# A change to a kernel

A Trainium2 kernel in raw Bass. Each change is traced through the code before it is run; then its result is given, and at the end why.

## The inputs

From the reference program:

~~~python
D_MODEL = 1024
BATCH = 1
SEQ = 1024
DEPTH = 2
GRID_W = 64
CTX_LEN = 256
HEAD_DIM = 64
NA_HEADS = 6
NA_WIN_ROWS = 8
NA_WIN_COLS = 16
GQA_HEADS = 6
GQA_KV_HEADS = 2
Q_BLOCK = 128
ROPE_THETA = 10000.0
HG_HEADS = 4
HG_CHUNK = 64
LB_FLOOR = 1e-30
WA = NA_HEADS * HEAD_DIM
WB = GQA_HEADS * HEAD_DIM
WKV = GQA_KV_HEADS * HEAD_DIM
WC = HG_HEADS * HEAD_DIM
MIX_WIDTH = WA + WB + WC
COL_LAYOUT = (('a_k', WA), ('a_v', WA), ('b_k', WKV), ('b_v', WKV), ('c_f', WC), ('c_b', WC), ('c_i', WC),
              ('a_q', WA), ('b_q', WB), ('c_q', WC), ('c_g', WC))
KEY_SIDE_COLS = 2 * WA + 2 * WKV + 3 * WC
IN_COLS = KEY_SIDE_COLS + WA + WB + 2 * WC
D_FF = 2816
CONV_W = 3
N_MOD = 6
DEEPNORM_ALPHA = (2.0 * DEPTH) ** 0.25
DEEPNORM_BETA = (8.0 * DEPTH) ** -0.25
LN_EPS = 1e-6
RMS_EPS = 1e-6
kernel_name = 'hybrid_natten_gqa_hgrn2_dit_block'
_drawn_inputs = setup_inputs
def setup_inputs(seed: int = 0) -> dict:
    key = jax.random.key(seed)
    ks = jax.random.split(key, 21)
    def nrm(k, shape, scale):
        return jax.random.normal(k, shape, jnp.float32) * scale
    D = D_MODEL
    return {
        'x': nrm(ks[0], (BATCH, SEQ, D), 1.0),
        'c': nrm(ks[1], (BATCH, D), 1.0),
        'ctx': nrm(ks[2], (BATCH, CTX_LEN, D), 1.0),
        'c_ctx': nrm(ks[3], (D,), 1.0),
        'w_ada': nrm(ks[4], (DEPTH, D, N_MOD * D), 0.5 * D ** -0.5),
        'b_ada': nrm(ks[5], (DEPTH, N_MOD * D), 0.02),
        'w_in': nrm(ks[6], (DEPTH, D, IN_COLS), D ** -0.5),
        'w_out': nrm(ks[7], (DEPTH, MIX_WIDTH, D), DEEPNORM_BETA * MIX_WIDTH ** -0.5),
        'na_rpb': nrm(ks[8], (DEPTH, NA_HEADS, 2 * NA_WIN_ROWS - 1, 2 * NA_WIN_COLS - 1), 0.1),
        'q_norm': 1.0 + nrm(ks[9], (DEPTH, HEAD_DIM), 0.02),
        'k_norm': 1.0 + nrm(ks[10], (DEPTH, HEAD_DIM), 0.02),
        'hg_lower_bound': 1.0 + nrm(ks[11], (DEPTH, 2, WC), 0.1),
        'hg_norm': 1.0 + nrm(ks[12], (DEPTH, HEAD_DIM), 0.02),
        'ln1_g': 1.0 + nrm(ks[13], (DEPTH, D), 0.02),
        'ln1_b': nrm(ks[14], (DEPTH, D), 0.02),
        'w_up': nrm(ks[15], (DEPTH, D, 2 * D_FF), D ** -0.5),
        'conv_w': nrm(ks[16], (DEPTH, CONV_W, 2 * D_FF), CONV_W ** -0.5),
        'conv_b': nrm(ks[17], (DEPTH, 2 * D_FF), 0.02),
        'w_down': nrm(ks[18], (DEPTH, D_FF, D), DEEPNORM_BETA * D_FF ** -0.5),
        'ln2_g': 1.0 + nrm(ks[19], (DEPTH, D), 0.02),
        'ln2_b': nrm(ks[20], (DEPTH, D), 0.02),
    }
def setup_inputs(seed=0):
    import zlib
    import numpy as np
    out = dict(_drawn_inputs(seed))
    spreads = {}
    factors = {'ctx': 6.899,
     'c_ctx': 3.063,
     'b_ada': 5.545,
     'na_rpb': 64.0,
     'q_norm': 23.527,
     'k_norm': 21.982,
     'hg_lower_bound': 8.0,
     'hg_norm': 51.434,
     'conv_b': 8.0}
    for name, (base, spread) in spreads.items():
        noise = np.random.default_rng([zlib.crc32(name.encode()), seed]).standard_normal(out[name].shape)
        drawn = base * np.exp(spread * noise) if base else spread * noise
        out[name] = jnp.asarray(drawn.astype(out[name].dtype))
    for name, factor in factors.items():
        out[name] = (out[name] * factor).astype(out[name].dtype)
    return out
~~~

## The kernel

This version passes the check below. Parts that the changes do not touch are left out, as marked.

~~~python
from contextlib import ExitStack
from functools import partial
import concourse.bass as bass
from concourse import mybir
P = 128
D = 1024
KT = D // P
LAT, CTX = 1024, 256
T = LAT + CTX
NT, NTL = T // P, LAT // P
DEPTH = 2
GRID_W, ROWS = 64, LAT // 64
# ... lines 13 to 15 left out
D_FF = 2816
FT = D_FF // P
NPAIR = FT // 2
N_MOD = 6
MODS = N_MOD * KT
# ... lines 21 to 35 left out
    first, last = max(p - 1, 0), min(p + 1, NTL - 1)
# ... lines 37 to 52 left out
C_PARTS = [(f"{x}{j}", COL["c_" + x] + P * j) for x in "fbqig" for j in range(2)]
# ... lines 54 to 67 left out
def q_tiles(l):
    return NT if l < DEPTH - 1 else NTL
# ... lines 70 to 76 left out
    for p, (first, many) in enumerate(stat_groups(nq)):
        if first <= i < first + many:
            return 4 * (i - first) + p
def pieces(nq):
    return [(0, 512, 0), (512, 512, 0)] + [(1024, 256, 1)] * (nq == NT)
# ... lines 82 to 88 left out
class Signal:
    def __init__(self, sem):
        self.sem, self.n = sem, 0
    def on(self, instruction, by=1):
        instruction.then_inc(self.sem, by)
        self.n += by
        return self.sem, self.n
# ... lines 96 to 108 left out
class Plan:
    def __init__(self):
        self.use, self.tile, self.tiles, self.tile_last, self.turn = {}, {}, [], [], {}
# ... lines 112 to 114 left out
        for l in range(DEPTH):
# ... lines 116 to 148 left out
            for i in range(NPAIR + 1):
                if i < NPAIR:
                    for f in (2 * i, 2 * i + 1):
                        for half in range(2):
# ... lines 153 to 163 stand in the diff
        else:
            self.slot("B", l, name, what)
    def broadcasts(self, st, many):
        for n in range(many):
# ... lines 168 to 172 left out
    def slot(self, *key):
        assert key not in self.use, key
        self.use[key] = len(self.use)
    def gemm(self, tile, *uses):
        self.tile[tile] = len(self.tiles)
        self.tiles.append(tile)
        for key in uses:
            if in_third(*key):
                self.third[key] = len(self.third)
# ... lines 182 to 187 stand in the diff
            e["stat"].append(("h", 0, i))
            e["xh"].append(("h", 0, i))
        for l in range(DEPTH):
# ... lines 191 to 205 left out
def spread(row):
    return bass.AP(tensor=row.tensor, offset=row.offset, ap=[[0, P], *row.ap])
def build(nc, x, c, ctx, c_ctx, w_ada, b_ada, w_in, w_out, na_rpb, q_norm, k_norm, hg_lower_bound, hg_norm,
          ln1_g, ln1_b, w_up, conv_w, conv_b, w_down, ln2_g, ln2_b,
          identity, reverse_columns, rotate_halves, swap_heads, head_means, level_masks, rope_cos, rope_sin, window_mask, out, dump=None):
    plan = Plan()
# ... lines 212 to 214 left out
    def nth(kind, *key):
        return ordinal[kind][key]
    with ExitStack() as stack:
# ... lines 218 to 220 left out
        psum = stack.enter_context(nc.psum_tensor("psum", [P, 8, 512], F32))
        top = [0]
        def place(name, shape, offset, dtype=F32):
            size = mybir.dt.size(dtype)
            for n in shape:
                size *= n
            assert offset + size <= ARENA, (name, offset + size)
            top[0] = max(top[0], offset + size)
            return nc.alloc_sbuf_tensor_at(name, [P, *shape], dtype, offset=ARENA_AT + offset)
        H, O, W = 0, 8 * KT * T, 12 * KT * T
# ... lines 231 to 235 left out
        y_chan = place("y_chan", [KT, T], O)
        w_raw = place("w_raw", [2, 3, KT * P], W)[:, :, 0]
        w_split = place("w_split", [2, 3, KT * P], W, F32R)
        w_hi, w_lo = w_split[:, :, 1], w_split[:, :, 2]
# ... lines 240 to 247 left out
        ident = keep("ident", [P])
# ... lines 249 to 253 left out
        mods = keep("mods", [DEPTH, MODS, 2])
# ... lines 255 to 273 left out
        def g(name, shape, at_float, dtype=F32):
            return place(name, shape, G + 4 * at_float, dtype)
# ... lines 276 to 285 left out
            j += sum(len(late_tiles(m)) - N_EARLY[m] for m in range(l)) - N_EARLY[l]
            return ada_late[:, j % 3], f"late_landed{j % 3}", 16 * (j // 3 + 1)
        n_xh = g("n_xh", [2, D], 2 * D)
# ... lines 289 to 299 stand in the diff
        sq = g("sq", [2, T], 8 * T)
        r_b = g("r_b", [T], 0)
        rank_rows = g("rank_rows", [T], T, F32R)
# ... lines 303 to 372 left out
        def both_halves(acc, second, many, rows_=slice(0, P)):
            a = acc[rows_]
            return bass.AP(tensor=a.tensor, offset=a.offset, ap=[list(a.ap[0]), [second, 2], [1, many]])
        f_hi = g("f_hi", [2, 2, T], 0, F32R)
        f_lo = g("f_lo", [2, 2, T], 4 * T, F32R)
# ... lines 378 to 382 left out
        for name in (
            "const_landed", "rows_landed", "cond_zeroed", "cond_ready", "fold_ready", "mods_rows", "mods_full", "rows_turned", "vec_ready",
# ... lines 385 to 391 stand in the diff
            "cols_ready", "rank_hi", "x1b_full", "x1b_taken", "corr_full0", "corr_full1", "corr_taken0", "corr_taken1", "hk_hi", "hk_ready", "first_landed0", "first_landed1", "first_landed2", "first_landed3", "first_landed4", "first_landed5", "first_landed6", "first_landed7", "first_landed8", "first_landed9", "first_hi", "first_ready",
            "ln_landed", "mean_ready", "rstd_ready", "xh_ready",
            "x1_ready", "x1_stored0", "x1_stored1",
# ... lines 395 to 402 left out
        def full(*key):
            if key in plan.third:
                return s["full_third"], plan.third[key] + 1
            n = plan.use[key]
            return s[f"full{n % 2}"], n // 2 + 1
        def freed(*key):
            if key in plan.third:
                return s["freed_third"], plan.third[key] + 1
            n = plan.use[key]
            return s[f"freed{n % 2}"], n // 2 + 1
        def slot(*key):
            if key in plan.third or key[0] == "A" and key[3] == "vt":
# ... lines 415 to 420 stand in the diff
            if a >= LAT:
                return slot(*key[:3], 0)[:, T - LAT + a:T - LAT + b]
            return slot(*key)[:, a:b]
        def shared(l, pair):
            return ("Y", l, pair, 1) in plan.third and q_tiles(l) == NT
# ... lines 426 to 438 left out
        def before(*key):
            if key in plan.third:
                return s["freed_third"], plan.third[key]
            n = plan.use[key]
            return (s[f"freed{n % 2}"], n // 2) if n >= 2 else None
# ... lines 444 to 453 left out
        def modulations_of(st):
            l, which = STAGES[st]
            m, first = (l + 1, 0) if which else (l, 3 * KT)
            return mods[:, m, first:first + KT], mods[:, m, first + KT:first + 2 * KT]
        def groups(l):
            return GROUPS if q_tiles(l) == NT else GROUPS[:2]
# ... lines 460 to 466 stand in the diff
            return s["phase_end"], 3 * PHASE[key]
        def n_bias_loads(l, r):
            return sum(STRIP_W * len(bias_rects(head)) for head in range(6 * l + 2 * r + 2)) + (ROWS + STRIP_W) * (l + 1)
        def leave(eng, last, *key):
            eng.wait_ge(*last)
            eng.sem_inc(s["phase_end"], 1)
        def all_left(eng, *key):
            eng.wait_ge(s["phase_end"], 3 * (PHASE[key] + 1))
        def end_phase(eng, last, *key):
            eng.wait_ge(*last)
            eng.sem_inc(s["phase_end"], 1)
            eng.wait_ge(s["phase_end"], 3 * (PHASE[key] + 1))
        block = stack.enter_context(nc.Block())
        @block.sync
        def _(sp):
            def load_ada(n):
                src = w_ada[0].rearrange("(k p) n -> p k n", p=P)[:, :, 512 * n:512 * (n + 1)]
                sp.dma_start(ada[n][:], src).then_inc(s[f"ada_landed{n}"], 16)
            def load_first(i):
                src = x[0, P * i:P * i + P, :] if i < NTL else ctx[0, P * (i - NTL):P * (i - NTL) + P, :]
                sp.dma_start(x_first[i], src).then_inc(s[f"first_landed{i}"], 16)
            for n, tokens in enumerate((range(0, 3), range(3, 6), range(6, NT), ())):
# ... lines 489 to 491 left out
                if n == 1:
                    sp.dma_start(masks_in[:], level_masks).then_inc(s["masks_landed"], 16)
            def load_weights(n):
                kind, l, a, *b = plan.tiles[n]
                dst = w_raw[:, n % 2].rearrange("p (k n) -> p k n", k=2 if kind == "down" else KT)
                if n >= 2:
                    sp.wait_ge(s["w_ready"], n - 1)
                landed = s[f"w_landed{n % 2}"]
                if kind == "out":
                    cols = w_out[l][:, P * a:P * a + P]
                    for rows_, at_, first, end in ((slice(0, P), 0, 0, 3), (slice(0, HD), 384, 3, 6),
                                                   (slice(HD, P), 576, 3, 6), (slice(0, P), 768, 6, 8)):
                        many = (rows_.stop - rows_.start) * (end - first)
                        sp.dma_start(dst[rows_, first:end, :],
                                     cols[at_:at_ + many].rearrange("(k p) n -> p k n", k=end - first)).then_inc(landed, 16)
                    return
                if kind == "in" and a in ("q0", "q1", "q2"):
                    first = COL["b_q"] + HD * int(a[1])
                    for half in range(2):
                        src = w_in[l].rearrange("(k p) n -> p k n", p=P)[:, :, first + 192 * half:first + 192 * half + HD]
                        sp.dma_start(dst[:, :, HD * half:HD * half + HD], src).then_inc(landed, 16)
# ... lines 513 to 530 left out
            ln_in = Signal(s["ln_landed"])
# ... lines 532 to 534 left out
            def load_residual(l, m):
                cols = slice(P * m, P * m + P)
                if l == 0:
                    for src, first in ((x[0], 0), (ctx[0], NTL)):
                        many = src.shape[0] // P
# ... lines 540 to 543 left out
            for l in range(DEPTH):
                for r in range(3):
                    weights_up_to("in", l, COL["a_q"] + P * r)
                    sp.wait_ge(*phase_entered("A", l, r))
                    if r == 0:
                        for qr in range(ROWS):
                            row = ROWS - 1 - qr
                            at_ = 0 if row < ROWS // 2 else GRID_W // 2
# ... lines 552 to 558 left out
                        if l:
                            sp.wait_ge(s["hk_ready"], 2 * KT)
                            sp.wait_ge(s["r_stored"], 16 * KT)
# ... lines 562 to 569 left out
                sp.wait_ge(*phase_entered("B", l))
# ... lines 571 to 573 left out
                def load_late(j):
                    m, a = late_tiles(l)[j]
                    behind = j if j < N_EARLY[l] else j - 2 if j >= N_EARLY[l] + 3 else 0
                    if behind:
                        sp.wait_ge(s["late_used"], first_late + behind)
# ... lines 579 to 582 left out
                sp.wait_ge(*phase_entered("C", l))
# ... lines 584 to 589 left out
                sp.wait_ge(*full("C", l, C_PARTS[-1][0]))
                for j in range(N_EARLY[l], len(late_tiles(l))):
                    load_late(j)
                sp.wait_ge(s["late_used"], n_late(l))
                weights_up_to("out", l, 1)
                sp.wait_ge(*phase_entered("O", l))
                for m in range(KT):
                    if m >= 2:
# ... lines 598 to 612 stand in the diff
            for k in range(2):
                sp.wait_ge(x_out[k].sem, x_out[k].n)
        @block.gpsimd
        def _(pool):
            def split_tile(n):
# ... lines 618 to 623 stand in the diff
                    .then_inc(s["w_ready"], 1)
            def decays_by_value(l):
                pool.wait_ge(s["el_ready"], l + 1)
                for k, (tile, way) in enumerate(WAYS):
                    pool.tensor_scalar(c_by[:, k], c_el[:, tile, way].unsqueeze(1).broadcast_to([P, HD, NCH]), 1.0, None,
                                       ALU.mult).then_inc(s["by_ready"], 1)
            done = 0
            for l in range(DEPTH):
                for n in range(done, plan.tile["in", l, C_PARTS[0][1]] + 1):
                    split_tile(n)
                done = plan.tile["in", l, C_PARTS[0][1]] + 1
                pool.wait_ge(s["khi_ready"], l + 1)
                pool.tensor_tensor(k_lo[:], b_k[:], k_hi[l][:].bitcast(F32), ALU.subtract).then_inc(s["klo_ready"], 1)
                for n in range(done, plan.tile["out", l, 0]):
                    split_tile(n)
                done = plan.tile["out", l, 0]
                decays_by_value(l)
                end = plan.tile["down", l, NPAIR - 1, 1] + 1
                for n in range(done, end):
                    split_tile(n)
                done = end
        @block.tensor
        def _(pe):
            def wait(token):
                if token is not None and token[1] > 0:
                    pe.wait_ge(*token)
            def fill(ins, *key):
                ins.then_inc(full(*key)[0], 1)
                return full(*key)
            def turn(out_ap, in_ap, rows_=P):
                return pe.transpose(out_ap, in_ap, ident[0:rows_, 0:rows_])
# ... lines 655 to 662 left out
            def correct(st, k, n):
                nq = q_tiles(STAGES[st][0])
                t0, tn, who = pieces(nq)[n]
                if nth("corr", st, k, n) > 2:
                    before_ = events["corr"][nth("corr", st, k, n) - 3]
                    wait(corr_taken(*before_))
# ... lines 669 to 671 left out
            def normed_gemms(st, tiles, keys):
                nq = q_tiles(STAGES[st][0])
                many = len(pieces(nq))
# ... lines 675 to 715 left out
            def spread_columns(nq, tiles, of, *key):
                wait(before(*key))
# ... lines 718 to 732 left out
            def spread_moments(l):
                nq = q_tiles(l)
                many = len(pieces(nq))
                done = len(pieces(NT)) * 2 * l
                for n in range(2):
                    for j, (t0, tn, _) in enumerate(pieces(nq)):
                        at_ = done + many * n + j
                        if many * n + j >= 2:
                            wait((s["x1b_taken"], at_ - 1))
                        for i in range(t0 // P, (t0 + tn) // P):
                            c_ = stat_place(nq, i)
# ... lines 744 to 749 stand in the diff
                wait(before(*key))
                halves = ((w_hi, x_hi), (w_hi, x_lo), (w_lo, x_hi))
                order = order or range(kt)
                for k in order:
                    if k in between:
                        between[k]()
                    if ready:
                        wait(ready(k))
                    for j, (w, a) in enumerate(halves):
                        weight = w[:, n % 2].rearrange("p (k n) -> p k n", k=kt)[:, k, col:col + P]
                        for t0, tn in parts:
                            last = pe.matmul(columns(key, t0, t0 + tn), weight, a[:, k, t0:t0 + tn],
                                             start=(k == order[0] and j == 0), stop=(k == order[-1] and j == 2))
                return fill(last, *(key if fills is True else fills)) if fills else None
# ... lines 764 to 774 left out
            turn(psum[:, 6, 472:478], rows[0:3 * DEPTH, 13, :], 3 * DEPTH).then_inc(s["rows_turned"], 1)
# ... lines 776 to 797 left out
            def turn_normed(key):
                wait((s["xh_ready"], nth("xh", *key)))
                wait(before(*key))
                acc = slot(*key)
# ... lines 802 to 875 left out
                                wait((s["w_ready"], plan.tile[tile] + 1))
# ... lines 877 to 981 left out
            def phase_c(l):
# ... lines 983 to 1023 left out
                def att(n, tile):
# ... lines 1025 to 1032 left out
                    acc = slot(*key)
# ... lines 1034 to 1056 left out
                def added(k):
# ... lines 1058 to 1061 left out
                    acc = slot(*key)
# ... lines 1063 to 1072 left out
                def outputs(tile, amid={}):
# ... lines 1074 to 1077 left out
                    acc = slot(*key)
                    def at_(head, c, b):
# ... lines 1080 to 1091 left out
                    done, begun = [], set()
# ... lines 1093 to 1140 left out
            def phase_o(l, last_mean_squares):
# ... lines 1142 to 1146 left out
                def turn_x(m, n):
                    t0, tn, _ = pieces(nq)[n]
                    def run():
                        done = 3 * m + n
# ... lines 1151 to 1154 left out
                        wait((s["xt_taken"], done))
# ... lines 1156 to 1160 left out
                for m in range(KT):
# ... lines 1162 to 1170 left out
                        wait((s["set_taken"], 4 * l + 1))
                        statistics(2 * l, 0)
                    if m >= 2:
# ... lines 1174 to 1183 stand in the diff
                            for half in range(2):
                                if f:
                                    gemm(("up", l, f, half), ("F", l, f, half), groups(l))
                                if f == 8 and l < DEPTH - 1:
# ... lines 1188 to 1199 stand in the diff
                                    wait(freed("Y", l, NPAIR - 2, 1))
                                def down(parts, **more):
                                    return gemm(("down", l, i - 1, q), ("Y", l, i - 1, m), parts, kt=2, col=P * (m % 4),
                                                x_hi=f_hi[:, (i - 1) % 2], x_lo=f_lo[:, (i - 1) % 2], **more)
                                if m < 2 and shared(l, i - 1):
                                    if m == 0:
                                        down(groups(l), fills=False)
                                    else:
                                        down(groups(l)[2:], fills=("Y", l, i - 1, 0))
                                        last = down(groups(l)[:2])
                                else:
                                    last = down(groups(l))
                                if i == NPAIR and m and l < DEPTH - 1:
                                    statistics(2 * l + 1, m - 1)
                if l < DEPTH - 1:
# ... lines 1215 to 1228 stand in the diff
                end_phase(pe, phase_b(l), "B", l)
# ... lines 1230 to 1236 stand in the diff
            def step(ins):
                token = own.on(ins)
                dve.wait_ge(*token)
# ... lines 1240 to 1242 left out
            def release(ins, *key):
                ins.then_inc(freed(*key)[0], 1)
                return freed(*key)
            def say(name, ins):
                ins.then_inc(s[name], 1)
# ... lines 1248 to 1270 left out
            for l in range(2):
                ins = dve.tensor_tensor(lb[:, 0, 4 * l:4 * l + 4], vec[:, 448 + 4 * l:452 + 4 * l], top_, ALU.subtract)
# ... lines 1273 to 1297 left out
            def moments(x_ap, key):
                n = nth("stat", *key)
                i = (n - 1) % NT
                w = (n - 1) // NT % 2
                for half in range(2):
                    tok = also(dve.bn_stats(bn[:, i, 6 * half:6 * half + 6], x_ap[:, 512 * half:512 * half + 512]))
                dve.wait_ge(*tok)
                say("mean_ready", dve.bn_aggr(mv[:, w, i, :], bn[:, i, :]))
            def mean_of(key):
                n = nth("stat", *key)
                return mv[:, (n - 1) // NT % 2, (n - 1) % NT, 0:1], rstd[:, (n - 1) // NT % 2, (n - 1) % NT:(n - 1) % NT + 1]
            def normed(dst, src, key):
                mean, r = mean_of(key)
# ... lines 1311 to 1599 left out
            def phase_c(l):
# ... lines 1601 to 1618 left out
                def longer(n, tile):
                    h = STEPS[n - 1]
                    for way, first, then in ((0, KF, QF), (1, QB, KB)):
# ... lines 1622 to 1628 left out
                        ins = dve.tensor_tensor(x, x, by, ALU.mult)
# ... lines 1630 to 1671 left out
            def gate(l, tile):
# ... lines 1673 to 1678 left out
            def gated_residual(key, m, l, mod, base):
                first_two = key[0] == "Y" and m < 2 and shared(l, key[2])
                ctx_too = q_tiles(l) == NT
                for a, b, who in [(0, LAT, 0)] + [(LAT, T, 1)] * ctx_too:
                    ins = dve.scalar_tensor_tensor(out=y_chan[:, m, a:b], in0=columns(key, a, b),
# ... lines 1684 to 1693 left out
            def phase_o(l):
# ... lines 1695 to 1710 left out
                if l:
                    residual_gains(2 * l - 1)
                    for n in range(2):
                        dve.wait_ge(*freed("old", l, n))
# ... lines 1715 to 1734 left out
                    last = gated_residual(key, m, l, 2, base)
                    if l and m + 2 < KT:
                        undo_residual(m + 2)
# ... lines 1738 to 1758 stand in the diff
            def phase_f(l):
                ctx_too = q_tiles(l) == NT
                norm_tail(2 * l)
# ... lines 1762 to 1764 left out
                def residual(k):
                    w = P * q_tiles(l)
                    x = y_chan[:, k, 0:w]
                    dve.wait_ge(s["x1b_taken"], moments_spread)
                    step(dve.tensor_tensor(x, x, x1_b[0][:, 0:w], ALU.mult))
                    say("xn_ready", dve.tensor_tensor(x, x, x1_b[1][:, 0:w], ALU.subtract))
                def conv(f, half):
                    key = ("F", l, f, half)
                    w = f_t[:, half]
                    acc = slot(*key)
                    dve.wait_ge(s["conv_start"], nth("conv", l, f, half))
                    parts = [(0, LAT)] + [(LAT, T)] * ctx_too
                    for j in (0, 2):
                        at_col = 224 * l + MODS + 2 * FT * j + FT * half + f
                        for a, b in parts:
                            dst, src = (w[:, a + 1:b], acc[:, a:b - 1]) if j == 0 else (w[:, a:b - 1], acc[:, a + 1:b])
                            ins = dve.scalar_tensor_tensor(out=dst, in0=src, scalar=vec[:, at_col:at_col + 1], in1=dst,
                                                           op0=ALU.mult, op1=ALU.add)
                            if (j, b) == (2, parts[-1][1]):
                                dve.wait_ge(*release(ins, *key))
# ... lines 1785 to 1789 left out
                def gated(f):
                    dve.wait_ge(s["silu_done"], nth("ff", l, f))
                    say("a_whole", dve.tensor_tensor(f_t[:, 0, 0:w], f_t[:, 0, 0:w], f_t[:, 1, 0:w], ALU.mult))
                def low_half(f):
                    dve.wait_ge(s["a_hi_ready"], nth("ff", l, f))
                    hi, lo = f_hi[:, f // 2 % 2, f % 2, 0:w], f_lo[:, f // 2 % 2, f % 2, 0:w]
                    say("a_ready", dve.tensor_tensor(lo, f_t[:, 0, 0:w], hi.bitcast(F32), ALU.subtract))
                def add_up(i, m):
                    key = ("Y", l, i, m)
                    dve.wait_ge(*full(*key))
                    if i:
                        dve.wait_ge(*freed("Y", l, i - 1, m))
                        if m == 1 and shared(l, i - 1):
                            dve.wait_ge(*freed("Y", l, i - 1, 0))
# ... lines 1804 to 1806 left out
                for i in range(NPAIR + 1):
                    if i < NPAIR:
# ... lines 1809 to 1820 left out
                        if i >= 2:
                            dve.wait_ge(*full("Y", l, i - 2, KT - 1))
# ... lines 1823 to 1830 left out
                            residual(4 * i + 3)
                        gated(f + 1)
                        if i == 3 and l < DEPTH - 1:
# ... lines 1834 to 1840 stand in the diff
                    if i == NPAIR - 1 and l < DEPTH - 1:
                        before_tail(2 * l + 1)
                return last
            for l in range(DEPTH):
                for r in range(3):
                    end_phase(dve, phase_a(l, r), "A", l, r)
# ... lines 1847 to 1854 stand in the diff
            def step(ins):
                token = own.on(ins)
                act.wait_ge(*token)
                return token
            def release(ins, *key):
                ins.then_inc(freed(*key)[0], 1)
                return freed(*key)
            def say(name, ins):
                ins.then_inc(s[name], 1)
            def copy(dst, src, scale=1.0):
                return act.activation(dst, src, ACT.Copy, scale=scale)
# ... lines 1866 to 1891 left out
            def rstd_of(key):
                n = nth("stat", *key)
                w, i = (n - 1) // NT % 2, (n - 1) % NT
                act.wait_ge(s["mean_ready"], n)
# ... lines 1896 to 1955 left out
            def norm_tail(st):
# ... lines 1957 to 1969 left out
                many = len(pieces(nq))
# ... lines 1971 to 1980 left out
            def phase_a(l, r):
# ... lines 1982 to 1987 left out
                for name, dst in (("k", a_k), ("v", a_vt)):
                    act.wait_ge(*full("A", l, r, name))
                    acc = slot("A", l, r, name)
# ... lines 1991 to 2137 left out
            def end_of_recurrence(l):
                nq = q_tiles(l)
                w = P * nq
                def take_outputs(tile):
# ... lines 2142 to 2144 left out
                    def by_token(x):
                        return x[:, 0:w].rearrange("p (b c t) -> p b c t", c=2, t=CHUNK)
# ... lines 2147 to 2179 left out
            def phase_o(l):
# ... lines 2181 to 2183 left out
                def residual(m):
                    if l == 0:
                        for n, (t0, tn, _) in enumerate(pieces(nq)):
                            act.wait_ge(s["xt_full"], 3 * m + n + 1)
                            if n == 0 and m >= 2:
                                act.wait_ge(*freed("W", l, m - 2))
# ... lines 2190 to 2201 left out
            def phase_post():
                for i in range(NTL):
                    rstd_of(("y", i))
                return s["rstd_ready"], nth("stat", "y", NTL - 1)
            def phase_f(l):
                w = T if q_tiles(l) == NT else LAT
                norm_tail(2 * l)
                def take_moments():
                    many = len(pieces(q_tiles(l)))
                    done = len(pieces(NT)) * 2 * l
                    for n in range(2):
# ... lines 2213 to 2218 stand in the diff
                                                    scale=res_gain[:, 0, k:k + 1], bias=res_gain[:, 1, k:k + 1]))
                for f in range(FT):
                    for half in range(2):
                        key = ("F", l, f, half)
                        act.wait_ge(*full(*key))
                        if f:
                            act.wait_ge(s["a_ready"], nth("ff", l, f - 1))
                        mid, shift = [224 * l + MODS + 2 * FT * j + FT * half + f for j in (1, 3)]
                        say("conv_start", act.activation(f_t[:, half, 0:w], slot(*key)[:, 0:w], ACT.Identity,
                                                         scale=vec[:, mid:mid + 1], bias=vec[:, shift:shift + 1]))
                        if half == 0:
                            if f == 0:
                                take_moments()
                            if f < 4:
                                residual(2 * f)
                            act.wait_ge(*freed(*key))
                            say("silu_done", act.activation(f_t[:, 0, 0:w], f_t[:, 0, 0:w], ACT.Silu))
                    if f < 4:
                        residual(2 * f + 1)
                    act.wait_ge(s["a_whole"], nth("ff", l, f))
                    if f >= 4 and f % 2 == 0:
                        act.wait_ge(*full("Y", l, f // 2 - 2, KT - 1))
# ... lines 2241 to 2247 stand in the diff
            for l in range(DEPTH):
                for r in range(3):
                    end_phase(act, phase_a(l, r), "A", l, r)
                end_phase(act, phase_b(l), "B", l)
# ... lines 2252 to 2258 stand in the diff
    import numpy as np
    lane = np.arange(P)
    eye = np.eye(P, dtype=np.float32)
# ... lines 2262 to 2274 left out
    axis, half, freq = lane % HD // 32, lane % 32 // 16, lane % 16
# ... lines 2276 to 2297 left out
~~~

## The check

Each version is built for the chip and then run in the instruction-level simulator with its race detector on. The run must end, and the outputs must be finite and agree with the reference within bounds. A version can fail by a data race, a semaphore race, a deadlock, NaN or inf, wrong values, a read of memory that it has not written, or a refusal by the build. The simulator fills memory that was never written with NaN and refuses most reads of bytes that still belong to an earlier tile. The race detector takes semaphore waits and drains, with what follows from them, as order. Queue order serves between TensorE's matmuls and transposes, except in the row-tile case below; on another engine it does not order a compute instruction's write after an earlier compute instruction's read, whatever the distance. It also counts as data races, when nothing orders them, two engines on one PSUM bank and 32-partition quadrant, reads included; two matmuls from different row tiles of one tiling mode into one bank and quadrant; and two Pool instructions in which different Q7 cores both read or both write the same 16 partitions, the cores being counted from each operand's start partition. A wait on an engine's compute instruction covers its earlier compute instructions. Most reads of SBUF or PSUM bytes last written under another tensor's name are refused, padding included.

## Change 1, to the kernel above

~~~diff
--- before.py
+++ after.py
@@ -153,11 +153,12 @@
                             self.gemm(("up", l, f, half), ("F", l, f, half))
                 if i:
                     for q in range(2):
-                        self.gemm(("down", l, i - 1, q), *[("Y", l, i - 1, m) for m in range(4 * q, 4 * q + 4)])
+                        if (l, i) == (DEPTH - 1, NPAIR):
+                            self.by_token(("down", l, i - 1, q))
+                        else:
+                            self.gemm(("down", l, i - 1, q), *[("Y", l, i - 1, m) for m in range(4 * q, 4 * q + 4)])
             if l < DEPTH - 1:
                 self.broadcasts(2 * l + 1, 2)
-        for i in range(NTL):
-            self.slot("y", i)
     def b_slot(self, l, what, name):
         if what == "rot":
             self.third["B", l, name, what] = len(self.third)
@@ -182,6 +183,10 @@
             else:
                 self.slot(*key)
         self.tile_last.append(uses[-1])
+    def by_token(self, tile):
+        self.tile[tile] = len(self.tiles)
+        self.tiles.append(tile)
+        self.tile_last.append(None)
     def events(self):
         e = {k: [] for k in ("stat", "xh", "unit", "bn", "kn", "xr", "xo", "osplit", "conv", "ff", "corr", "split")}
         for i in range(NT):
@@ -289,11 +294,12 @@
         xh_t = place("xh_t", [KT, T], H + 4 * KT * T)
         first_t = g("first_t", [2, T], 2 * D)
         n_r = g("n_r", [2, D], 6 * D)
-        n_x1 = g("n_x1", [2, D], 8 * D)
+        n_x1 = g("n_x1", [2, D], 6 * T)
         x_homes = [*(H + 4 * D * n for n in range(6)), O + 4096 * KT, O + 4096 * KT + 4 * D, G + 32 * D, G + 36 * D]
         x_first = [place(f"x_first{i}", [D], at_)[:] for i, at_ in enumerate(x_homes)]
-        n_g = g("n_g", [D], 10 * D)
-        n_b = g("n_b", [D], 11 * D)
+        tails = place("tails", [KT, T], O)
+        n_g, n_b = tails[:, :, LAT:LAT + P], tails[:, :, LAT + P:T]
+        gate_row = place("gate_row", [KT, T], H)[:, :, LAT:LAT + P]
         o_x = g("o_x", [2, NT, P], 0)
         o_res = g("o_res", [2, T], 4 * T)
         o_rb = [g(f"o_rb{n}", [LAT], (4 + n) * T) for n in range(2)]
@@ -385,7 +391,7 @@
             "ada_landed0", "ada_landed1", "ada_landed2", "ada_landed3", "masks_landed", "ada_used", "mods_ready", "late_landed0", "late_landed1",
             "late_landed2", "early_landed", "late_used", "lb_shifted", "lb_exps", "lb_ready",
             "phase_end",
-            "w_landed0", "w_landed1", "w_hi_done", "w_ready",
+            "w_landed0", "w_landed1", "gates_spread", "w_gated", "y_full", "y_freed", "w_hi_done", "w_ready",
             "full0", "full1", "freed0", "freed1", "full_third", "freed_third",
             "res_landed0", "res_landed1", "r_stored", "set_built", "set_full", "set_taken", "xt_full", "xt_taken",
             "xn_ready", "res_ready", "sq_ready2", "stats_done", "sraw_ready", "scol_full", "var_ready", "act_rstd", "gain_col",
@@ -415,6 +421,9 @@
                 return psum[:, 8 - (2 if key in plan.third else 3):8, :].rearrange("p b n -> p (b n)")
             n = plan.use[key] % 2
             return psum[:, 3 * n:3 * n + 3, :].rearrange("p b n -> p (b n)")
+        def final(i):
+            before_ = ("Y", DEPTH - 1, NPAIR - 2, (1, KT - 2, KT - 1)[i % 3])
+            return before_, slot(*before_)[:, 0:D]
         def columns(key, a, b):
             if key not in plan.third:
                 return slot(*key)[:, a:b]
@@ -460,7 +469,6 @@
         phases = []
         for l in range(DEPTH):
             phases += [("A", l, 0), ("A", l, 1), ("A", l, 2), ("B", l), ("C", l), ("O", l), ("F", l)]
-        phases += [("post",)]
         phases = [("h0",)] + phases
         PHASE = {key: n for n, key in enumerate(phases)}
         def phase_entered(*key):
@@ -598,15 +606,15 @@
                         weights_up_to("out", l, m)
                         sp.wait_ge(*freed("W", l, m - 2))
                     load_residual(l, m)
+                if l == DEPTH - 1:
+                    ln_in.on(sp.dma_start(n_g, spread(ln2_g[l]).rearrange("p (k n) -> p k n", n=P)), 16)
+                    ln_in.on(sp.dma_start(n_b, spread(ln2_b[l]).rearrange("p (k n) -> p k n", n=P)), 16)
                 weights_up_to("down", l, NPAIR - 1, 1)
                 if l < DEPTH - 1:
                     weights_up_to("in", l + 1, COL["a_v"])
                     for m in range(KT):
                         sp.wait_ge(*freed("Y", l, NPAIR - 1, m))
                         sp.dma_start(r_mid[m], y_chan[:, m, 0:LAT]).then_inc(s["r_stored"], 16)
-            sp.wait_ge(*phase_entered("post"))
-            ln_in.on(sp.dma_start(n_g[:], spread(ln2_g[DEPTH - 1])), 16)
-            ln_in.on(sp.dma_start(n_b[:], spread(ln2_b[DEPTH - 1])), 16)
             for i in range(NTL):
                 sp.wait_ge(s["x1_ready"], i + 1)
                 x_out[i % 2].on(sp.dma_start(out[0][P * i:P * i + P, :], n_x1[:, i % 2, :]), 16)
@@ -618,6 +626,15 @@
                 pool.wait_ge(s[f"w_landed{n % 2}"], w_counts[n])
                 if n >= 2:
                     pool.wait_ge(*full(*plan.tile_last[n - 2]))
+                kind, l, a, *b = plan.tiles[n]
+                if (kind, l, a) == ("down", DEPTH - 1, NPAIR - 1):
+                    q = b[0]
+                    if q == 0:
+                        pool.wait_ge(s["gates_spread"], 2)
+                    raw = w_raw[:, n % 2].rearrange("p (k m c) -> p k m c", k=2, c=P)
+                    pool.tensor_tensor(raw, raw, gate_row[:, 4 * q:4 * q + 4].unsqueeze(1).broadcast_to([P, 2, 4, P]), ALU.mult)\
+                        .then_inc(s["w_gated"], 1)
+                    pool.wait_ge(s["w_gated"], q + 1)
                 pool.tensor_scalar(w_hi[:, n % 2], w_raw[:, n % 2], 1.0, None, ALU.mult).then_inc(s["w_hi_done"], 1)
                 pool.wait_ge(s["w_hi_done"], n + 1)
                 pool.tensor_tensor(w_lo[:, n % 2], w_raw[:, n % 2], w_hi[:, n % 2].bitcast(F32), ALU.subtract)\
@@ -744,6 +761,14 @@
                             last = turn(psum[:, 6 + (many * n + j) % 2, P * i - t0:P * i - t0 + P],
                                         token[:, n, c_:c_ + 1].broadcast_to([P, P]))
                         last.then_inc(s["x1b_full"], 1)
+            def spread_gates(l):
+                done = len(pieces(NT)) * 2 * l + 2 * len(pieces(q_tiles(l)))
+                for half in range(2):
+                    wait((s["x1b_taken"], done - 1 + half))
+                    for m in range(4):
+                        gate = mods[:, l, 5 * KT + 4 * half + m, 0:1]
+                        last = turn(psum[:, 6 + half, P * m:P * m + P], gate.broadcast_to([P, P]))
+                    last.then_inc(s["x1b_full"], 1)
             def gemm(tile, key, parts, kt=KT, col=0, x_hi=h_hi, x_lo=h_lo, ready=None, between={}, order=None, fills=True):
                 n = plan.tile[tile]
                 wait((s["w_ready"], n + 1))
@@ -1174,10 +1199,43 @@
                         statistics(2 * l, m - 1)
                 statistics(2 * l, KT - 1)
                 return s["stats_done"], KT * (2 * l + 1)
+            def last_by_token(l):
+                pair = NPAIR - 1
+                def half_products(i, q):
+                    n = plan.tile["down", l, pair, q]
+                    acc = final(i)[1][:, 512 * q:512 * q + 512]
+                    wait((s["w_ready"], n + 1))
+                    tokens = slice(P * i, P * i + P)
+                    for k in range(2):
+                        for j, (w, a) in enumerate(((w_hi, f_hi), (w_hi, f_lo), (w_lo, f_hi))):
+                            last = pe.matmul(acc, a[:, pair % 2, k, tokens],
+                                             w[:, n % 2].rearrange("p (k n) -> p k n", k=2)[:, k],
+                                             start=q == 0 and k == 0 and j == 0, stop=q == 1 and k == 1 and j == 2)
+                    return last
+                def old_sum(i, q):
+                    for m in range(4 * q, 4 * q + 4):
+                        wait(freed("Y", l, pair - 1, m))
+                        last = pe.matmul(final(i)[1][:, P * m:P * m + P], y_chan[:, m, P * i:P * i + P], ident[:],
+                                         start=m == 4, stop=m == 3)
+                    return last
+                def begin(i):
+                    wait(freed(*final(i)[0]) if i < 3 else (s["y_freed"], i - 2))
+                    half_products(i, 0)
+                    for q in range(2):
+                        old_sum(i, q)
+                wait((s["a_ready"], nth("ff", l, 2 * pair + 1)))
+                begin(0)
+                for i in range(NTL):
+                    if i + 1 < NTL:
+                        begin(i + 1)
+                    half_products(i, 1).then_inc(s["y_full"], 1)
+                return s["y_full"], NTL
             def phase_f(l):
                 norm_tail(2 * l)
                 normed_gemms(2 * l, [("up", l, 0, half) for half in range(2)], [("F", l, 0, half) for half in range(2)])
                 spread_moments(l)
+                if l == DEPTH - 1:
+                    spread_gates(l)
                 for i in range(NPAIR + 1):
                     if i < NPAIR:
                         for f in (2 * i, 2 * i + 1):
@@ -1188,12 +1246,15 @@
                                     if half == 0:
                                         wait(freed("Y", l, 2, 1))
                                     setup_rows(2 * l + 1, half)
-                    if i:
+                    if (l, i) == (DEPTH - 1, NPAIR):
+                        last = last_by_token(l)
+                    elif i:
                         wait((s["a_ready"], nth("ff", l, 2 * i - 1)))
                         for q in range(2):
                             for m in range(4 * q, 4 * q + 4):
                                 if (i, m) == (1, 1):
-                                    wait((s["x1b_taken"], len(pieces(NT)) * 2 * l + 2 * len(pieces(q_tiles(l)))))
+                                    wait((s["x1b_taken"], len(pieces(NT)) * 2 * l + 2 * len(pieces(q_tiles(l)))
+                                          + 2 * (l == DEPTH - 1)))
                                 if (i, m) == (5, 1) and l < DEPTH - 1:
                                     wait((s["set_taken"], 2 * (2 * l + 1) + 2))
                                 if (i, m) == (NPAIR, 1) and l < DEPTH - 1:
@@ -1215,14 +1276,6 @@
                     statistics(2 * l + 1, KT - 1)
                     return s["stats_done"], KT * (2 * l + 2)
                 return last
-            def phase_post():
-                for i in range(NTL):
-                    key = ("y", i)
-                    wait(before(*key))
-                    for k in range(KT):
-                        last = turn(slot(*key)[:, P * k:P * k + P], y_chan[:, k, P * i:P * i + P])
-                    last = fill(last, *key)
-                return last
             for l in range(DEPTH):
                 for r in range(3):
                     end_phase(pe, phase_a(l, r), "A", l, r)
@@ -1230,7 +1283,6 @@
                 last_mean_squares = phase_c(l)
                 end_phase(pe, phase_o(l, last_mean_squares), "O", l)
                 end_phase(pe, phase_f(l), "F", l)
-            end_phase(pe, phase_post(), "post")
         @block.vector
         def _(dve):
             own = Signal(s["dve_step"])
@@ -1738,21 +1790,21 @@
                 return last
             def phase_post():
                 dve.wait_ge(s["ln_landed"], 32)
-                for i in range(NTL + 1):
-                    if i < NTL:
-                        dve.wait_ge(*full("y", i))
-                        moments(slot("y", i)[:, 0:D], ("y", i))
-                    if i:
-                        key = ("y", i - 1)
-                        mean, r = mean_of(key)
-                        x = n_x1[:, (i - 1) % 2]
-                        if i > 2:
-                            dve.wait_ge(s[f"x1_stored{(i - 1) % 2}"], 16 * ((i - 1) // 2))
-                        dve.wait_ge(s["mean_ready"], nth("stat", *key))
-                        dve.wait_ge(*release(dve.scalar_tensor_tensor(out=x, in0=slot(*key)[:, 0:D], scalar=mean, in1=n_g[:],
-                                                                      op0=ALU.subtract, op1=ALU.mult), *key))
-                        dve.wait_ge(s["rstd_ready"], nth("stat", *key))
-                        say("x1_ready", dve.scalar_tensor_tensor(out=x, in0=x, scalar=r, in1=n_b[:], op0=ALU.mult, op1=ALU.add))
+                for i in range(NTL):
+                    key = ("y", i)
+                    y = final(i)[1]
+                    dve.wait_ge(s["y_full"], i + 1)
+                    moments(y, key)
+                    mean, r = mean_of(key)
+                    x = n_x1[:, i % 2].rearrange("p (k n) -> p k n", n=P)
+                    if i > 1:
+                        dve.wait_ge(s[f"x1_stored{i % 2}"], 16 * (i // 2))
+                    dve.wait_ge(s["mean_ready"], nth("stat", *key))
+                    say("y_freed", dve.scalar_tensor_tensor(out=x, in0=y.rearrange("p (k n) -> p k n", n=P), scalar=mean,
+                                                            in1=n_g, op0=ALU.subtract, op1=ALU.mult))
+                    dve.wait_ge(s["y_freed"], i + 1)
+                    dve.wait_ge(s["rstd_ready"], nth("stat", *key))
+                    say("x1_ready", dve.scalar_tensor_tensor(out=x, in0=x, scalar=r, in1=n_b, op0=ALU.mult, op1=ALU.add))
                 for k in range(2):
                     dve.wait_ge(s[f"x1_stored{k}"], 16 * NTL // 2)
                 return s["x1_ready"], NTL
@@ -1834,7 +1886,7 @@
                             setup_sums(2 * l + 1)
                             setup_rows(2 * l + 1, 0)
                     for m in range(KT):
-                        if i:
+                        if i and (l, i) != (DEPTH - 1, NPAIR):
                             last = add_up(i - 1, m)
                         if m == (1 if i else 0) and i < NPAIR:
                             low_half(f + 1)
@@ -1847,8 +1899,11 @@
                 end_phase(dve, phase_b(l), "B", l)
                 phase_c(l)
                 end_phase(dve, phase_o(l), "O", l)
-                end_phase(dve, phase_f(l), "F", l)
-            end_phase(dve, phase_post(), "post")
+                if l < DEPTH - 1:
+                    end_phase(dve, phase_f(l), "F", l)
+                else:
+                    phase_f(l)
+            end_phase(dve, phase_post(), "F", DEPTH - 1)
         @block.scalar
         def _(act):
             own = Signal(s["act_step"])
@@ -2213,6 +2268,14 @@
                         for j, (t0, tn, _) in enumerate(pieces(q_tiles(l))):
                             act.wait_ge(s["x1b_full"], done + many * n + j + 1)
                             say("x1b_taken", copy(x1_b[n][:, t0:t0 + tn], psum[:, 6 + (many * n + j) % 2, 0:tn]))
+                    if l == DEPTH - 1:
+                        for half in range(2):
+                            at_ = done + 2 * many + half + 1
+                            act.wait_ge(s["x1b_full"], at_)
+                            ins = copy(gate_row[:, 4 * half:4 * half + 4], psum[:, 6 + half].rearrange("p (m n) -> p m n", n=P))
+                            say("x1b_taken", ins)
+                            act.wait_ge(s["x1b_taken"], at_)
+                            act.sem_inc(s["gates_spread"], 1)
                 def residual(k):
                     act.wait_ge(s["xn_ready"], KT * 2 * l + k + 1)
                     say("res_ready", act.activation(y_chan[:, k, 0:w], y_chan[:, k, 0:w], ACT.Identity,
@@ -2241,7 +2304,7 @@
                     say("a_hi_ready", copy(f_hi[:, f // 2 % 2, f % 2, 0:w], f_t[:, 0, 0:w]))
                 act.preload_act_table_set(LN_EXP_SET)
                 if l == DEPTH - 1:
-                    return s["silu_done"], nth("ff", l, FT - 1)
+                    return phase_post()
                 for m in range(KT):
                     squares(2 * l + 1, m, ("Y", l, NPAIR - 1, m))
                 return s["sq_ready2"], KT * (2 * l + 2)
@@ -2252,7 +2315,6 @@
                 phase_c(l)
                 end_phase(act, phase_o(l), "O", l)
                 end_phase(act, phase_f(l), "F", l)
-            end_phase(act, phase_post(), "post")
 _INS = ["x", "c", "ctx", "c_ctx", "w_ada", "b_ada", "w_in", "w_out", "na_rpb", "q_norm", "k_norm", "hg_lower_bound",
         "hg_norm", "ln1_g", "ln1_b", "w_up", "conv_w", "conv_b", "w_down", "ln2_g", "ln2_b"]
 def shape_constants():
~~~

### Trace

1. The hunks, in order.
 - Plan: the last pair's "down" tiles register through `by_token` (tile_last None, no Y slots). The `("y", i)` slots go.
 - Placement: `n_x1` moves to float 6*T of G. `n_g`/`n_b` become views of `tails` at O, and `gate_row` is a view at H.
 - Semaphores: `gates_spread`, `w_gated`, `y_full`, `y_freed`. `final(i)` picks PSUM. The "post" phase goes.
 - SP: the ln2 loads move into the l=1 O stage.
 - Pool: multiplies the last two weight tiles by the gates.
 - PE: `spread_gates`, `last_by_token`, a new x1b count, `phase_post` removed.
 - DVE: `phase_post` rewritten, the last `add_up` skipped, phase ends moved.
 - ACT: gate copies, and `phase_post` runs inside `phase_f`.

2. Plan. Does anything index the None? Pool uses `plan.tile_last[n - 2]`. For ("down",1,10,0), n-2 is ("down",1,9,0), last use Y(9,3). For (10,1) it is (9,1), last use Y(9,7). Both None entries are the last two tiles, so n-2 never reaches them in printed code. Printed waits on Y pair 10 sit under `l < DEPTH - 1`; ACT reaches `f // 2 - 2` = 8 at f=20, DVE `i - 2` = 8 at i=10. Closed for the printed lines.

3. PSUM choice. `final(i)` cycles over Y(1,9,1), Y(1,9,6) and Y(1,9,7). The m=1 waits on x1b_taken and set_taken, with `shared` testing Y(..,1) in plan.third, indicate m=1 in third: banks 6-7. m=6 and m=7 are consecutive uses from one `gemm` call, so their parities differ: banks 0-1 and 3-4. Three disjoint homes of 1024 columns. After Y(9,7) no later use takes a slot. `begin(i)` for i<3 waits `freed(*final(i)[0])`; i=3 waits y_freed 1, which is tile 0's release; i=7 waits 5, which is tile 4's, and 4%3 = 7%3 = 1. Reuse is ordered.

4. Accumulation, tile 0. Bank 6: `half_products(0,0)` starts at k=0, j=0, covers 512 columns, then `old_sum(0,0)` has `start=m == 4` false for m=0..3, so it adds. Bank 7: m=4 starts, clearing the bank's bits; m=5..7 find clear bits and overwrite, as the Trainium skill's PSUM page states. Then `half_products(0,1)` has start false and finds 512 set bits, so it adds. Could the next tile's start, issued between, clear anything? It targets other banks. Sums are right, and each output is at most one bank.

5. Shapes and meaning. lhsT `a[:, 0, k, tokens]` is [128,128], pair 10%2=0; rhs w for k is [128,512]; both F32R. The result is tokens by channels 512q onward. `old_sum` multiplies F32 y_chan by F32 ident, giving y_chan transposed. The gate for latents is mods row 5*KT, column 0, applied to weight columns, equal to scaling the product by channel. The body of `add_up` that uses the gate is left out; the gate index agrees with gated_residual's use of mod 2 for the first branch.

6. Are y_chan and f current? `old_sum` waits `freed("Y",1,9,m)` for each m; DVE at i=10 runs add_up(9,m), which remains because only i=11 is skipped. `a_ready` for f=21 is awaited, and it follows low_half and a_hi. Semaphore order gives the cross-engine read.

7. Gate spreading. l=1: done=6, many=2, moments end at x1b 10. PE half 0 waits x1b_taken 9: items 0, 1, 2 taken, bank 6 free. Half 1 waits 10: bank 7 free. ACT waits x1b_full 11 and 12, copies, waits its own x1b_taken 11 and 12, then `sem_inc`. The wait covers the weak point that a sequencer increment does not mean completion. PE's first third use at (1,1) waits 6+4+2=12. `residual` waits `moments_spread`, an earlier count that later increments only exceed. Broadcast turn: out[token, c] = gate[c]; ACT writes [P,4,128]. Good.

8. Does ACT deadlock here? PE issues spreads right after the f=0 gemms without any wait beyond ACT's takes; ACT takes them at f=0, half 0, after conv_start, with F(0,0) already full. No cycle.

9. gate_row bytes: columns 1024-1151 of each H row. If h_hi is the first [KT,T] there (placement left out), l=1 F uses only `GROUPS[:2]` and 0:w columns, so nothing reads or rewrites them. Earlier readers are behind phase ends. Pool reads under the same name after gates_spread 2.

10. Pool. raw viewed as [P,2,4,128] is 1024 elements; gate_row slice [P,4,128] is broadcast over 2; three free dims each, SBUF only. The in-place multiply increments w_gated, then waits q+1 before splitting. The wait also satisfies the warning about different Q7 cores. w_landed is awaited before. Nothing is loaded afterward into those raw slots.

11. tails. n_g takes columns 1024-1151 and n_b 1152-1279 of y_chan's rows. At l=1, ctx_too is false and from the O stage on all y_chan accesses stop at 1024. The loads come after `phase_entered("O",1)`, when all three engines have left C; the O-stage inputs default to h_hi/h_lo, not O. r_mid stores of layer 0 read 0:LAT and are awaited through r_stored. ln_in still makes two loads, and DVE waits 32. Read under `tails`, written under `tails`. Other tenants of O in C are left out, but the phase wait covers them.

12. n_x1 occupies floats 7680-9727; f_lo spans 5120-10239, slot 1 being 7680-10239. Is f_lo still read? Pair 10 reads slot 0, floats 5120-7679, which touches nothing of n_x1. Slot 1 belongs to pair 9, whose matmuls precede y_full 1 on PE, and MATMULs complete in program order. DVE writes n_x1 only after y_full 1. Boundaries meet exactly at 7680 without overlap.

13. DVE post, first and last trips. i=0: y_full 1, bn_stats, mean_ready, STT into n_x1[0] with y_freed, wait y_freed 1, rstd_ready, second STT gives x1_ready. i=2 waits x1_stored0 ≥16; i=7 waits x1_stored1 ≥48. SP stores by x1_ready. The bn reads precede the y_freed STT on DVE, and a wait on it covers earlier ones. PE begin(i+1) precedes y_full i+1: begin(3) needs y_freed 1, which needs only y_full 1, already given. begin(7) needs y_freed 5, with y_full 5 given. No cycle.

14. Phase counts. Each of PE, DVE and ACT ends ("F",1) once: DVE skips it in the loop and does it after post; ACT returns phase_post's rstd token. SP no longer waits on "post". ACT rstd waits mean_ready, which DVE issues without needing ACT's phase end. Counts match.

15. Weighing. The riskiest new access is n_x1 over f_lo, closed by y_full plus the pair's slot parity; next is banks 6-7 for the gates, closed by x1b_taken 9, 10 and 12. No printed line yields a fault. The remaining uncertainty is in unseen placements and uses of tile_last. The forecast is that the version passes.

Verdict before the run: it passes the check (chance of passing: 83 in 100).

### Result

The version passed the check. It also gave the right result on a Trainium2 chip.

## Why change 1 passed

A near version deadlocked:

~~~text
DeadlockException: Deadlock detected!
simulate(): machine quiescent with 21 timeline(s) still parked — deadlock:
  core 0 I-24783: parked on SemWait { wait: SyncWait { sync_type: semaphore, id: 134, ant_name: Some("freed1"), wait_mode: sem_ge_imm, wait_value: Some(196), wait_reg: None }, receive_overhead_ns: 12 }
  core 0 I-29989: parked on SemWait { wait: SyncWait { sync_type: semaphore, id: 131, ant_name: Some("full0"), wait_mode: sem_ge_imm, wait_value: Some(197), wait_reg: None }, receive_overhead_ns: 7 }
[cut]
~~~

From that version to this one (the hunks that bear on the fault; one other is left out):

~~~diff
--- before.py
+++ after.py
@@ -160,6 +160,4 @@
             if l < DEPTH - 1:
                 self.broadcasts(2 * l + 1, 2)
-        for i in range(NTL):
-            self.slot("y", i)
     def b_slot(self, l, what, name):
         if what == "rot":
@@ -424,4 +422,7 @@
             n = plan.use[key] % 2
             return psum[:, 3 * n:3 * n + 3, :].rearrange("p b n -> p (b n)")
+        def final(i):
+            before_ = ("Y", DEPTH - 1, NPAIR - 2, (1, KT - 2, KT - 1)[i % 3])
+            return before_, slot(*before_)[:, 0:D]
         def columns(key, a, b):
             if key not in plan.third:
@@ -1203,5 +1204,5 @@
                 def half_products(i, q):
                     n = plan.tile["down", l, pair, q]
-                    acc = slot("y", i)[:, 512 * q:512 * q + 512]
+                    acc = final(i)[1][:, 512 * q:512 * q + 512]
                     wait((s["w_ready"], n + 1))
                     tokens = slice(P * i, P * i + P)
@@ -1215,9 +1216,9 @@
                     for m in range(4 * q, 4 * q + 4):
                         wait(freed("Y", l, pair - 1, m))
-                        last = pe.matmul(slot("y", i)[:, P * m:P * m + P], y_chan[:, m, P * i:P * i + P], ident[:],
+                        last = pe.matmul(final(i)[1][:, P * m:P * m + P], y_chan[:, m, P * i:P * i + P], ident[:],
                                          start=m == 4, stop=m == 3)
                     return last
                 def begin(i):
-                    wait(before("y", i))
+                    wait(freed(*final(i)[0]) if i < 3 else (s["y_freed"], i - 2))
                     half_products(i, 0)
                     for q in range(2):
@@ -1228,6 +1229,6 @@
                     if i + 1 < NTL:
                         begin(i + 1)
-                    fill(half_products(i, 1), "y", i)
-                return full("y", NTL - 1)
+                    half_products(i, 1).then_inc(s["y_full"], 1)
+                return s["y_full"], NTL
             def phase_f(l):
                 norm_tail(2 * l)
@@ -1790,21 +1791,19 @@
             def phase_post():
                 dve.wait_ge(s["ln_landed"], 32)
-                for i in range(NTL + 1):
-                    if i < NTL:
-                        dve.wait_ge(*full("y", i))
-                        moments(slot("y", i)[:, 0:D], ("y", i))
-                    if i:
-                        key = ("y", i - 1)
-                        mean, r = mean_of(key)
-                        x = n_x1[:, (i - 1) % 2]
-                        if i > 2:
-                            dve.wait_ge(s[f"x1_stored{(i - 1) % 2}"], 16 * ((i - 1) // 2))
-                        dve.wait_ge(s["mean_ready"], nth("stat", *key))
-                        x = x.rearrange("p (k n) -> p k n", n=P)
-                        y = slot(*key)[:, 0:D].rearrange("p (k n) -> p k n", n=P)
-                        dve.wait_ge(*release(dve.scalar_tensor_tensor(out=x, in0=y, scalar=mean, in1=n_g,
-                                                                      op0=ALU.subtract, op1=ALU.mult), *key))
-                        dve.wait_ge(s["rstd_ready"], nth("stat", *key))
-                        say("x1_ready", dve.scalar_tensor_tensor(out=x, in0=x, scalar=r, in1=n_b, op0=ALU.mult, op1=ALU.add))
+                for i in range(NTL):
+                    key = ("y", i)
+                    y = final(i)[1]
+                    dve.wait_ge(s["y_full"], i + 1)
+                    moments(y, key)
+                    mean, r = mean_of(key)
+                    x = n_x1[:, i % 2].rearrange("p (k n) -> p k n", n=P)
+                    if i > 1:
+                        dve.wait_ge(s[f"x1_stored{i % 2}"], 16 * (i // 2))
+                    dve.wait_ge(s["mean_ready"], nth("stat", *key))
+                    say("y_freed", dve.scalar_tensor_tensor(out=x, in0=y.rearrange("p (k n) -> p k n", n=P), scalar=mean,
+                                                            in1=n_g, op0=ALU.subtract, op1=ALU.mult))
+                    dve.wait_ge(s["y_freed"], i + 1)
+                    dve.wait_ge(s["rstd_ready"], nth("stat", *key))
+                    say("x1_ready", dve.scalar_tensor_tensor(out=x, in0=x, scalar=r, in1=n_b, op0=ALU.mult, op1=ALU.add))
                 for k in range(2):
                     dve.wait_ge(s[f"x1_stored{k}"], 16 * NTL // 2)
~~~

The easiest place to break is the hand-over of PSUM between PE and DVE over the eight token tiles. PE runs one tile ahead: `begin(i + 1)` is issued before `half_products(i, 1)`, whose completion announces tile i. So `begin(i + 1)` may only wait for something that does not need tile i to be full.

The line that keeps this right is `wait(freed(*final(i)[0]) if i < 3 else (s["y_freed"], i - 2))` with three homes from `(1, KT - 2, KT - 1)[i % 3]`. For `begin(3)` it asks `y_freed` 1, which DVE gives after `y_full` 1, already announced before `begin(3)`. For `begin(7)` it asks 5, needing `y_full` 5, announced before too.

The near version used `before("y", i)` on two alternating slots, and its DVE loop ran `dve.wait_ge(*full("y", i))` and `moments` for tile i before the `release` of tile i-1. PE's `begin(i + 1)` there needs tile i-1 released, DVE needs tile i full first, and tile i becomes full only after `begin(i + 1)`. The message shows a wait on `freed1` at 196 and one on `full0` at 197, likely PE and DVE in this cycle; it does not name the engines. The new DVE loop also releases each tile in its own trip.

The trace in hindsight. The forecast was right. Steps 3 and 13 decided it: three disjoint homes, and `begin(3)` needing only `y_full` 1, `begin(7)` only `y_full` 5; both recount. Step 12's boundary also recounts: 4*1280 + 2*1280 = 7680 = 6*1280, and `n_x1` ends before 9728.

Steps 2, 3, 5, 9 and 11 lean on left-out lines: other uses of `tile_last`, the third-slot rule for m=1, the body of `add_up`, the `h_hi` placement and other tenants of O. The result settles these doubts for the simulator, and the reported chip run gave the right result.

To carry over. When a producer starts buffer i+1 before announcing buffer i, check that its wait for a free buffer needs only announcements already issued: here that took three homes, or a consumer that frees tile i-1 without first waiting for tile i.
